# A change to a kernel

A Trainium2 kernel in raw Bass. Each change is traced through the code before it is run; then its result is given, and at the end why.

## The inputs

From the reference program:

~~~python
D_MODEL = 1024
BATCH = 1
SEQ = 1024
DEPTH = 2
DEC_BATCH = 8
DEC_SEQ = 8
PAST_LEN = 2048
PAGE_SIZE = 128
N_EVEN = (DEPTH + 1) // 2
N_ODD = DEPTH // 2
HEAD_DIM = 64
NSA_HEADS = 8
NSA_KV_HEADS = 2
NSA_GROUP = NSA_HEADS // NSA_KV_HEADS
CMP_BLOCK = 64
SEL_BLOCK = CMP_BLOCK
CMP_HIDDEN = 64
SEL_TOPK = 16
NSA_WINDOW = 512
SEL_FORCE = 1.0e4
SSM_HEADS = 8
SSM_HEAD_DIM = 64
SSM_D_INNER = SSM_HEADS * SSM_HEAD_DIM
SSM_GROUPS = 2
SSM_STATE = 128
SSM_CONV = 4
SSM_CHUNK = 128
SSM_CONV_DIM = SSM_D_INNER + 2 * SSM_GROUPS * SSM_STATE
SWA_HEADS = 16
SWA_KV_HEADS = 2
SWA_GROUP = SWA_HEADS // SWA_KV_HEADS
SWA_WINDOW = 128
FFN_HIDDEN = -(-8 * D_MODEL // (3 * 256)) * 256
Q_BLK = 128
RMS_EPS = 1e-6
NSA_WIDTH = NSA_HEADS * HEAD_DIM
NSA_KV_WIDTH = 2 * NSA_KV_HEADS * HEAD_DIM
EVEN_SPLITS = (NSA_WIDTH, NSA_KV_WIDTH, NSA_KV_WIDTH, NSA_KV_WIDTH, 3 * NSA_HEADS, SSM_D_INNER, SSM_CONV_DIM, SSM_HEADS)
EVEN_PROJ = sum(EVEN_SPLITS)
F32 = jnp.float32
~~~

The reference program's inputs, by name, type and shape:

~~~text
x_prompt: float32 [1, 1024, 1024]
x_sample: float32 [8, 8, 1024]
cache_nsa_cmp_kv: float32 [1, 160, 128, 2, 2, 64]
cache_nsa_slc_kv: float32 [1, 160, 128, 2, 2, 64]
state_nsa_win_kv: float32 [1, 8, 512, 2, 2, 64]
state_ssm: float32 [1, 8, 8, 64, 128]
state_ssm_conv: float32 [1, 8, 3, 1024]
state_swa_kv: float32 [1, 8, 128, 2, 2, 64]
page_table: int32 [8, 16]
norm_mix: float32 [2, 1024]
norm_ffn: float32 [2, 1024]
norm_final: float32 [1024]
w_in_even: float32 [1, 1024, 2848]
w_out_even: float32 [1, 1024, 1024]
cmp_pe_k: float32 [1, 64, 64]
cmp_w1_k: float32 [1, 64, 64, 64]
cmp_w2_k: float32 [1, 64, 64]
cmp_pe_v: float32 [1, 64, 64]
cmp_w1_v: float32 [1, 64, 64, 64]
cmp_w2_v: float32 [1, 64, 64]
ssm_conv_w: float32 [1, 4, 1024]
ssm_conv_b: float32 [1, 1024]
ssm_dt_bias: float32 [1, 8]
ssm_a_log: float32 [1, 8]
ssm_d: float32 [1, 8]
ssm_norm: float32 [1, 512]
w_in_odd: float32 [1, 1024, 1280]
w_out_odd: float32 [1, 1024, 1024]
swa_sinks: float32 [1, 16]
w_gate_up: float32 [2, 1024, 5632]
w_down: float32 [2, 2816, 1024]
~~~

## The kernel

This version passes the check below. Parts that the changes do not touch are left out, as marked.

~~~python
from contextlib import ExitStack
import numpy as np
import concourse.bass as bass
from concourse import mybir
F32 = mybir.dt.float32
F32R = mybir.dt.float32r
I32 = mybir.dt.int32
ALU = mybir.AluOpType
ACT = mybir.ActivationFunctionType
AX_X = mybir.AxisListType.X
P = 128
HALF = 64
D_MODEL = 1024
KC = D_MODEL // P
SEQ = 1024
NB = 8
DL = 8
TS = NB * DL
T = SEQ + TS
PT = SEQ // P
NT = PT + 1
# ... lines 22 to 26 left out
G = 2
# ... lines 28 to 35 left out
SH = 8
# ... lines 37 to 54 left out
WCOL = 256
# ... lines 56 to 142 left out
        self.engine, self.sem, self.n = engine, sem, 0
# ... lines 144 to 147 left out
def build(nc, d, const):
    ctx = ExitStack()
    with ctx:
# ... lines 151 to 153 left out
        def sem(name):
            if name not in sems:
                sems[name] = ctx.enter_context(nc.semaphore(name))
            return sems[name]
# ... lines 158 to 174 left out
        def at(start, *shape, parts=P):
            size = int(np.prod(shape))
            v = arena[0:parts, start:start + size]
            if len(shape) == 2:
                v = v.rearrange("p (a b) -> p a b", a=shape[0])
            if len(shape) == 3:
                v = v.rearrange("p (a b c) -> p a b c", a=shape[0], b=shape[1])
            if len(shape) == 4:
                v = v.rearrange("p (a b c e) -> p a b c e", a=shape[0], b=shape[1], c=shape[2])
            return v
        xT = at(x0, KC, T)
        hT = at(h0, KC, T)
        kv2 = 4096
# ... lines 188 to 203 left out
        ident = sb("ident", [P, P])
        ones = sb("ones", [P, P])
        cols = sb("cols", [P, 84])
        row40 = sb("row40", [1, 40])
# ... lines 208 to 212 left out
        rtok = sb("rtok", [P, NT])
# ... lines 214 to 216 left out
        gd = sb("gd", [P, NT, 32])
        gates = gd[:, :, 0:24]
        sinks = sb("sinks", [P, R1, G])
        sink_col = sb("sink_col", [P, 1])
# ... lines 221 to 225 left out
        ps = ctx.enter_context(nc.psum_tensor("ps", [P, 8, 512], F32))
# ... lines 227 to 243 left out
        for m in range(1, 3):
            c = COL_KV + m * WCOL
            panels.append(lambda w, c=c: [(w[:, :, :], w_in0[:, :, c:c + WCOL])])
        for m in range(4):
            c = COL_X + m * WCOL
            panels.append(lambda w, c=c: [(w[:, :, :], w_in0[:, :, c:c + WCOL])])
        def query_panel(src, heads, rp):
            def pieces(w):
                out = []
                for r in range(2):
                    for g in range(G):
                        c = (g * heads + 2 * rp + r) * HD
                        out.append((w[:, :, r * P + g * HD:r * P + g * HD + HD], src[:, :, c:c + HD]))
# ... lines 257 to 260 left out
        for m in range(2):
            c = COL_Z + m * WCOL
            panels.append(lambda w, c=c: [(w[:, :, :], w_in0[:, :, c:c + WCOL])])
        PROJ0 = len(panels)
        dense = []
        def out_panel0(m):
            src = d["w_out_even"][0]
            def pieces(w):
                n = slice(m * WCOL, (m + 1) * WCOL)
                out = [(w[g * HD:(g + 1) * HD, 0:R0, :],
                        src[g * 256:(g + 1) * 256, n].rearrange("(r e) n -> e r n", e=HD)) for g in range(G)]
                return out + [(w[:, R0:, :], src[512:1024, n].rearrange("(c p) n -> p c n", p=P))]
            return pieces
        def out_panel1(m):
            src = d["w_out_odd"][0]
            def pieces(w):
                n = slice(m * WCOL, (m + 1) * WCOL)
                return [(w[g * HD:(g + 1) * HD, :, :],
                         src[g * 512:(g + 1) * 512, n].rearrange("(r e) n -> e r n", e=HD)) for g in range(G)]
            return pieces
        def down_cols(f, e):
            return KC * WCOL // (e - f)
        def ffn_panels(l):
            for kind, f, e in FSTEPS:
# ... lines 285 to 289 left out
                for c in range(0, D_MODEL, n):
# ... lines 291 to 303 left out
        w_kv0 = at(w0 - 256, KC, WCOL + 32)
# ... lines 305 to 352 left out
        LANDED = 32
        ROWS = (1 + PT + 80, 48)
        xg = [at(o, m + SHIFT, 256) for o, m in zip((kv0, kv0 + 2176), ROWS)]
# ... lines 356 to 362 stand in the diff
        conv_out = at(3072, 1, 1024, parts=(NB + 1) * XPAD)[:, 0]
        rows84 = at(40192, 1, P, parts=84)[:, 0]
        sinkx = at(40320, 1, P, parts=1)[:, 0]
# ... lines 366 to 369 left out
        pe_hid = cst[:, 712:714]
# ... lines 371 to 375 left out
        adt = cst[:, 624:624 + NT * SH].rearrange("p (i h) -> p i h", h=SH)
# ... lines 377 to 385 left out
        m_de = [small[:, 8 * k:8 * k + 8] for k in range(2)]
        m_all = [small[:, 16 + 8 * k:24 + 8 * k] for k in range(2)]
        s0_in = at(z0, NB, 4, SN)
# ... lines 389 to 401 stand in the diff
            "w2_in": [(w2[0:HD, 0], d["cmp_w2_k"][0]), (w2[HD:, 0], d["cmp_w2_k"][0]),
                      (w2[0:HD, 1], d["cmp_w2_v"][0]), (w2[HD:, 1], d["cmp_w2_v"][0])],
            "pe_in": [(xg[0][b * BLK:(b + 1) * BLK, 1 + PT, kv * P + g * HD:kv * P + (g + 1) * HD], d[n][0])
# ... lines 405 to 413 left out
        def load(e, name, after=None):
            if after:
                e.wait_ge(stage_end, END[after])
            for dst, src in loads[name]:
                e.dma_start(dst, src).then_inc(sem(name), 16)
        def loaded(e, name):
            e.wait_ge(sem(name), 16 * len(loads[name]))
        stores = [0]
        def store(e, dst, src):
            stores[0] += 1
            e.dma_start(dst, src).then_inc(stored, 16)
        def rows(x):
            return x.rearrange("t a g e -> t (a g e)")
        def tile_n(i):
            return P if i < PT else TS
        def toks(i):
            return slice(i * P, i * P + tile_n(i))
        rs_flat = rstd[:].rearrange("p a b -> p (a b)")[:, 0:T]
        PIECES = [("kv", m, i) for m in range(3) for i in range(NT)]
        for kind, units in (("x", XC), ("q", R0), ("z", R0)):
            PIECES += [(kind, u, j) for u in range(units) for j in range(len(SPLIT))]
        FIRST = {kind: [p[0] for p in PIECES].index(kind) for kind in ("kv", "x", "q", "z")}
        def piece_bank(p):
            return 4 + p % 4 if p < FIRST["q"] else 6 + p % 2
        def by_act(p):
            kind, _, i = PIECES[p]
            return kind in "xqz" or kind == "kv" and i % 2 == 0
        def evictions(p):
            return sum(by_act(o) == by_act(p) for o in range(p + 1))
# ... lines 443 to 451 stand in the diff
            e.wait_ge(sem(f"front_{engine}"), FRONT_STEPS[engine].index(name) + 1)
        def x_loaded(e, i):
            e.wait_ge(sem(f"x_in{(i + 1) // 2}"), 16 if i == 0 else 32)
        class Pieces:
# ... lines 456 to 460 left out
            def one(self):
# ... lines 462 to 467 left out
                if before:
                    piece_evicted(pe, before[-1])
                out = ps[:, piece_bank(p)]
                for k in range(KC):
                    if kind == "kv":
                        n = WCOL if u else WCOL + 32
                        mm = nc.tensor.matmul(out[0:tile_n(i), 0:n], hT[:, k, toks(i)], self.w[:, k, 0:n],
                                              start=k == 0, stop=k == KC - 1)
                    else:
                        a, b = SPLIT[i]
                        mm = nc.tensor.matmul(out[:, 0:b - a], self.w[:, k, u % 2 * P:(u % 2 + 1) * P], hT[:, k, a:b],
                                              start=k == 0, stop=k == KC - 1)
                mm.then_inc(sem("piece"), 1)
                if kind in "xqz" and u % 2 == 1 and i == len(SPLIT) - 1 or kind == "kv" and i == NT - 1:
                    self.E.free_panel(sem("piece"), p + 1)
# ... lines 483 to 488 stand in the diff
                    self.n += 1
                    if by_act(p) != self.act:
                        continue
                    self.e.wait_ge(sem("piece"), p + 1)
                    done = sem("piece_out_act" if self.act else "piece_out_dve")
                    copy = nc.scalar.copy if self.act else nc.vector.tensor_copy
                    src = ps[:, piece_bank(p)]
                    if kind in "xqz":
                        a, b = SPLIT[i]
                        src = src[:, 0:b - a]
# ... lines 499 to 507 stand in the diff
                        copy(zT[:, u, a:b], src).then_inc(done, 1)
                    elif b > SEQ:
                        copy(xbc[:, u, XPAD + a:XPAD + SEQ], src[:, 0:SEQ - a])
                        copy(tail[:, u, :, XPAD:], src[:, SEQ - a:].rearrange("p (b t) -> p b t", b=NB)).then_inc(done, 1)
                    else:
                        copy(xbc[:, u, XPAD + a:XPAD + b], src).then_inc(done, 1)
        def front_pe(pe, E):
            loaded(pe, "ident_in")
            piece = Pieces(pe, E)
# ... lines 517 to 561 stand in the diff
            step_wait(pe, "dve", "adt")
            nc.tensor.matmul(ps[:, 2, 192:192 + PT * SH], causal, adt[:, 0:PT].rearrange("p i h -> p (i h)"),
                             start=True, stop=True)
            nc.tensor.matmul(ps[0:TS, 2, 256:256 + SH], causal8, adt[0:TS, PT], start=True, stop=True)\
                .then_inc(sem("front_pe"), 1)
            piece(4)
            step_wait(pe, "dve", "tails")
            keys_pe(pe, 0)
            piece(4)
            values_pe(pe, 0)
            piece(5)
            step_wait(pe, "dve", "blocks0")
# ... lines 574 to 581 left out
            step_wait(pe, "dve", "packed")
            for c in range(XC):
                mm = nc.tensor.transpose(ps[0:27, 4 + c // 4, (c % 4) * P:(c % 4 + 1) * P], conv_pack[:, c], ident[:])
            mm.then_inc(sem("front_pe"), 1)
            step_wait(pe, "dve", "blocks1")
# ... lines 587 to 607 left out
        def keys_pe(pe, batch):
            m = ROWS[batch]
            step_wait(pe, "act", f"hidden{batch}")
# ... lines 611 to 616 left out
            mm.then_inc(sem("front_pe"), 1)
        def values_pe(pe, batch):
            first, last = BATCH[batch]
            step_wait(pe, "dve", f"keys{batch}")
            for s in range((last - first) // NPAGE):
                mm = nc.tensor.transpose(ps[0:NCB, 2 + s // 4, (s % 4) * P:(s % 4 + 1) * P],
                                         vcT[batch][:, s * NCB:(s + 1) * NCB], ident[:])
            mm.then_inc(sem("front_pe"), 1)
        def front_dve(dve, E):
            v, ch = nc.vector, E.chain
# ... lines 627 to 673 stand in the diff
            v.tensor_copy(dtok[:, 0:PT, 8:16], ps[:, 2, 192:192 + PT * SH].rearrange("p (i h) -> p i h", h=SH))
            v.tensor_copy(dtok[0:TS, PT, 8:16], ps[0:TS, 2, 256:256 + SH])
            v.memset(xbc[:, :, 0:XPAD], 0.0)
            v.tensor_copy(tail[:, :, :, 0:XPAD], ps[:, 2, 0:192].rearrange("p (c b k) -> p c b k", c=XC, b=NB))\
                .then_inc(sem("front_dve"), 1)
# ... lines 679 to 686 left out
            step_wait(dve, "pe", "conv_out_tr")
            for h in range(2):
                i = v.tensor_copy(conv_out[:, h * 512:(h + 1) * 512], ps[0:27, 4 + h])
            i.then_inc(sem("front_dve"), 1)
            ssm_dve(dve, E)
        def softplus_dve(dve, E):
# ... lines 693 to 695 left out
            ch(v.tensor_tensor(x, gd[:, :, 24:32], dt_bias.unsqueeze(1).to_broadcast([P, NT, SH]), ALU.add))
            ch(v.tensor_scalar(e, x, -1.0, None, ALU.mult))
            v.tensor_tensor(e, e, x, ALU.max).then_inc(sem("front_dve"), 1)
            v.tensor_scalar(dt, x, 0.0, None, ALU.max)
            step_wait(dve, "act", "exp_dt")
            ch(v.tensor_scalar(e2, e, 2.0, None, ALU.add))
            ch(v.reciprocal(e2, e2))
# ... lines 703 to 709 left out
            v.scalar_tensor_tensor(out=adt, in0=dt, scalar=-1.0, in1=a_exp.unsqueeze(1).to_broadcast([P, NT, SH]),
                                   op0=ALU.mult, op1=ALU.mult).then_inc(sem("front_dve"), 1)
        def conv_parts(c):
            for part in range(2):
                out = acc[c % 2][:, 0:SEQ] if part == 0 else acc[c % 2][:, SEQ:].rearrange("p (b t) -> p b t", b=NB)
                taps = [xbc[:, c, k:k + SEQ] if part == 0 else tail[:, c, :, k:k + DL] for k in range(CONV)]
                yield out, taps
        def taps_dve(dve, E, c):
            v = nc.vector
            dve.wait_ge(sem("conv_first"), c + 1)
            v.tensor_copy(conv_pack[:, c, 0:XPAD], xbc[:, c, SEQ:SEQ + XPAD])
            i = v.tensor_copy(conv_pack[:, c, XPAD:27].rearrange("p (b k) -> p b k", b=NB), tail[:, c, :, DL:DL + XPAD])
            if c == XC - 1:
                i.then_inc(sem("front_dve"), 1)
            for k in range(1, CONV):
                w = cols[:, CONV_W + k * XC + c:CONV_W + k * XC + c + 1]
# ... lines 726 to 730 left out
        def keys_dve(dve, E, batch):
            v = nc.vector
            m, (first, last) = ROWS[batch], BATCH[batch]
            step_wait(dve, "pe", f"w2{batch}")
# ... lines 735 to 737 left out
            if batch == 0:
                v.tensor_copy(kcp.rearrange("p (n b) -> p n b", b=2), got[:, 0, 1:1 + PT])
                for b in range(2):
                    v.tensor_copy(vcp.rearrange("p (h n b) -> p h n b", h=8, b=2)[:, :, :, b],
                                  got[:, 1, 1:1 + PT, 1 - b].unsqueeze(1).to_broadcast([P, 8, PT]))
            for b in range(2):
                i = v.tensor_copy(vcT[batch].rearrange("p (n b) -> p n b", b=2)[:, :, b], got[:, 1, r:r + n, 1 - b])
            i.then_inc(sem("front_dve"), 1)
        def values_dve(dve, E, batch):
            s0, s1 = BATCH[batch][0] // NPAGE, BATCH[batch][1] // NPAGE
            step_wait(dve, "pe", f"values{batch}")
            for k, s in enumerate(range(s0, s1, 4)):
                e = min(s + 4, s1)
# ... lines 751 to 756 stand in the diff
            nc.scalar.activation(small[:, 63:64], eps_c[:], ACT.Sqrt)
            evict = Evict(act, True)
            def root(i):
                n = tile_n(i)
                x_loaded(act, i)
                E.chain(nc.scalar.activation(sq_junk[0:n], xin[i][0:n], ACT.Square, accum_out=rtok[0:n, i:i + 1]))
# ... lines 763 to 781 stand in the diff
            for p in range(NT, FIRST["x"]):
                evict()
                if p == 2 * NT - 4:
                    loaded(act, "table_in")
# ... lines 786 to 792 left out
            piece_evicted(act, NT - 2)
# ... lines 794 to 796 left out
            step_wait(act, "dve", "tails")
            for c in range(XC):
                evict(3)
                piece_evicted(act, FIRST["x"] + 3 * c + 2)
                for out, taps in conv_parts(c):
                    i = nc.scalar.activation(out, taps[0], ACT.Identity, scale=cols[:, CONV_W + c:CONV_W + c + 1],
                                             bias=cols[:, CONV_B + c:CONV_B + c + 1])
# ... lines 804 to 813 left out
        def hidden_act(act, batch):
            act.wait_ge(sem("w1_used"), (batch + 1) * W1_CHUNKS)
            step_wait(act, "dve", "pe_hid")
            for kv in range(2):
                i = nc.scalar.activation(hid[batch][:, kv], ps[:, kv, 0:2 * ROWS[batch]], ACT.Gelu_apprx_tanh,
                                         bias=pe_hid[:, kv:kv + 1])
# ... lines 820 to 822 left out
        def lay_rows(E, dst, src):
            E.chain(nc.gpsimd.tensor_copy(by_element(dst), src.rearrange("p i (k g e) -> p (i k) g e", k=2, g=G)))
# ... lines 825 to 831 left out
            for i in range(p, p + n, SHIFT):
                lay_rows(E, page_rows(batch, i, SHIFT), page_rows(batch, i + SHIFT, SHIFT))
        def front_pool(pool, E):
# ... lines 835 to 842 stand in the diff
            pool.dma_start(rows(d["cmp_prompt"][0, 0]).rearrange("(i p) n -> p i n", p=P), cmp_raw)\
                .then_inc(sem("conv_stored"), 16)
            pool.dma_start(d["cmp_sample"][0].rearrange("b t a g e -> (b t) (a g e)"), cmp_new).then_inc(sem("conv_stored"), 16)
# ... lines 846 to 858 left out
            piece_evicted(pool, 3 * NT - 1)
            piece_evicted(pool, 3 * NT - 2)
            store(pool, rows(d["slc_prompt"][0, 0]).rearrange("(i p) n -> p i n", p=P), kvt[:, 0:PT, 0:256])
            store(pool, d["slc_sample"][0].rearrange("b t a g e -> (b t) (a g e)"), kvt[0:TS, PT, 0:256])
            store(pool, rows(d["win_prompt"][0, 0]).rearrange("(i p) n -> p i n", p=P), kvt[:, 4:PT, 256:512])
            for b in range(NB):
                store(pool, rows(d["win_sample"][0, b])[WIN0 - DL:], kvt[b * DL:(b + 1) * DL, PT, 256:512])
# ... lines 866 to 875 left out
            step_wait(pool, "dve", "conv_out")
# ... lines 877 to 907 left out
        def front_sp(sp, weights):
            load(sp, "ident_in")
            for i in range(NT):
                src = d["x_prompt"][0, i * P:(i + 1) * P] if i < PT else d["x_sample"].rearrange("b t n -> (b t) n")
                sp.dma_start(xin[i][0:tile_n(i)], src).then_inc(sem(f"x_in{(i + 1) // 2}"), 16)
                if i == 2:
                    weights(1)
            loaded(sp, "table_in")
# ... lines 916 to 922 stand in the diff
            cache_pages(sp, 0, 42, 53)
            cache_pages(sp, 0, 64, 72)
            weights(SLOTS + 2)
# ... lines 926 to 931 left out
            load(sp, "ssm_state_in")
            load(sp, "cmp_bias_in")
            weights(PROJ0)
            sp.wait_ge(sem("piece"), len(PIECES))
            load(sp, "bias_in")
        def order_of(c):
            return 0 if c == PT else c + 1
        def ssm_pe(pe, E, piece):
            def before(c):
                n, t, k = tile_n(c), toks(c), order_of(c)
# ... lines 942 to 944 left out
                for j in range(4):
                    nc.tensor.transpose(ps[0:n, 0, j * P:(j + 1) * P], xc[:, j, t], ident[:])
                for g in range(G):
                    nc.tensor.transpose(ps[0:n, 1, g * P:(g + 1) * P], xc[:, 4 + g, t], ident[:])
                    nc.tensor.matmul(ps[0:n, 1, 256 + g * P:256 + g * P + n], xc[:, 4 + g, t], xc[:, 6 + g, t],
                                     start=True, stop=True)
                if c == PT:
                    nc.tensor.matmul(ps[0:TS, 1, 320:328], last_tok, dtok[0:TS, PT, 8:16], start=True, stop=True)
                    for h in range(SH):
                        j = h // 2
                        nc.tensor.matmul(ps[h % 2 * HD:(h % 2 + 1) * HD, 1, 448 + 8 * j:456 + 8 * j],
                                         adt[0:TS, PT, h:h + 1].to_broadcast([TS, HD]), own_seq, start=True, stop=True)
                for h in range(SH):
                    mm = nc.tensor.matmul(ps[:, 2 + h // 4, (h % 4) * n:(h % 4 + 1) * n],
                                          adt[0:n, c, h:h + 1].to_broadcast([n, P]), causal if c < PT else causal8,
# ... lines 960 to 964 left out
            step_wait(pe, "dve", "conv_out")
            loaded(pe, "ssm_state_in")
# ... lines 967 to 969 left out
            for b in range(NB + 1):
                if b < NB:
                    for j in range(4):
                        mm = nc.tensor.transpose(ps[:, 4 * (1 - b % 2), j * P:(j + 1) * P], s0_in[:, b, j], ident[:])
# ... lines 974 to 985 left out
            step_wait(pe, "dve", "own_rows")
# ... lines 987 to 1019 left out
            for j in range(4):
                mm = nc.tensor.transpose(ps[:, 4, j * P:(j + 1) * P], m_st[:, 2 * j:2 * j + 2], ident[:])
            mm.then_inc(sem("front_pe"), 1)
        def scores_pe(pe):
            for p in range(FIRST["z"] - 2, FIRST["z"]):
                piece_evicted(pe, p)
            for i in range(PT):
                for r in range(R0):
                    for g in range(G):
                        o = (i * R0 + r) * PCB
                        half = slice(g * HD, (g + 1) * HD)
                        mm = nc.tensor.matmul(ps[:, 6 + g, o:o + PCB], qT[half, r, toks(i)], kcp[half], start=True, stop=True)
            mm.then_inc(sem("front_pe"), 1)
            step_wait(pe, "dve", "kc_added")
        def ssm_dve(dve, E):
# ... lines 1035 to 1089 left out
            i.then_inc(sem("front_dve"), 1)
# ... lines 1091 to 1109 left out
            step_wait(dve, "pe", "final_tr")
            v.tensor_copy(s0t, ps[:, 4]).then_inc(sem("front_dve"), 1)
        def scores_dve(dve):
            loaded(dve, "cmp_bias_in")
            dve.wait_ge(sem("conv_stored"), 64)
            step_wait(dve, "pe", "kc_scores")
# ... lines 1116 to 1118 left out
            i.then_inc(sem("front_dve"), 1)
        def scores_max_dve(dve, E):
            v, ch = nc.vector, E.chain
            step_wait(dve, "dve", "kc_added")
# ... lines 1123 to 1125 left out
            v.tensor_tensor(s3, s3, cm.unsqueeze(2).to_broadcast([P, 64, PCB]), ALU.subtract).then_inc(sem("front_dve"), 1)
        def scores_p_dve(dve, E):
            v, ch = nc.vector, E.chain
            s3 = sc.rearrange("p i (h n) -> p (i h) n", n=PCB)
            step_wait(dve, "act", "kc_exp")
# ... lines 1131 to 1137 left out
            v.tensor_tensor(s3, s3, cden.unsqueeze(2).to_broadcast([P, 64, PCB]), ALU.mult).then_inc(sem("front_dve"), 1)
        def ssm_act(act, E, evict):
# ... lines 1140 to 1155 left out
            for b in range(NB):
# ... lines 1157 to 1159 left out
                nc.scalar.copy(s0t, ps[:, 4 * (1 - b % 2)]).then_inc(sem("s0t_ready"), 1)
# ... lines 1161 to 1163 left out
            for c in range(PT):
# ... lines 1165 to 1167 left out
                if c == 3:
                    step_wait(act, "dve", "kc_max")
# ... lines 1170 to 1174 left out
        def ssm_pool(pool, E):
# ... lines 1176 to 1179 left out
            step_wait(pool, "dve", "final")
# ... lines 1181 to 1234 left out
        def window_load(e, b):
            src = d["state_nsa_win_kv"][0, b].rearrange("(j p) a g e -> p j a (g e)", p=P)
            for h, dst in enumerate((win_k[b], win_v[b])):
                e.dma_start(dst, src[:, :, h]).then_inc(sem(f"win_in{SEQ_SLOT[b]}"), 16)
        def attn_pe(pe, E):
            step_wait(pe, "dve", "final")
# ... lines 1241 to 1250 left out
            step_wait(pe, "dve", "kc_p")
            for i in range(PT):
                mm = nc.tensor.transpose(ps[:, 6 + i // 4, (i % 4) * P:(i % 4 + 1) * P], sc[:, i], ident[:])
            mm.then_inc(sem("front_pe"), 1)
# ... lines 1255 to 1282 left out
            def compressed(ri):
                r, i, _ = UNITS[2 * ri]
                if ri == 0:
                    step_wait(pe, "dve", "pc")
# ... lines 1287 to 1340 left out
        def attn_dve(dve, E):
# ... lines 1342 to 1346 left out
            step_wait(dve, "pe", "turned")
            for k in range(2):
                i = v.tensor_copy(pcT[:, 4 * k:4 * k + 4], ps[:, 6 + k].rearrange("p (i t) -> p i t", i=4))
            i.then_inc(sem("front_dve"), 1)
# ... lines 1351 to 1416 left out
        def attn_act(act, E):
            act.wait_ge(sem("kt_tr"), 2)
            nc.scalar.copy(kW, ps[:, 3:6].rearrange("p b c -> p (b c)")[:, 0:T]).then_inc(sem("kt_w"), 1)
# ... lines 1420 to 1429 left out
            def base(ri):
                r, i, _ = UNITS[2 * ri]
                act.wait_ge(sem("at_cmp"), ri + 1)
                nc.scalar.copy(oN[:, r, toks(i)], ps[:, 6 + ri % 2, 256:384]).then_inc(sem("at_base"), 1)
            def factors(ri):
# ... lines 1435 to 1437 left out
                nc.scalar.copy(fac[ri % 2], ps[:, 6 + ri % 2, 2 * P:4 * P]).then_inc(sem("at_fac"), 1)
# ... lines 1439 to 1518 left out
        def dec_sp(sp):
            step_wait(sp, "pe", "turned")
# ... lines 1521 to 1562 left out
        def dec_pe(pe, E):
# ... lines 1564 to 1574 left out
            done = [0]
# ... lines 1576 to 1582 left out
            def turn_keys(b, j):
# ... lines 1584 to 1588 left out
                for i in range(4):
                    src = page_k[b][:, 4 * j + i] if j < 4 else win_k[b][:, i]
# ... lines 1591 to 1608 left out
            def values(bp):
                pe.wait_ge(sem("dt_e"), bp + 1)
                for j in range(6):
                    bank = group("p", bp, j)
                    if j < 5:
                        for i in range(4):
                            src = ds[:, 8 * j + 2 * i:8 * j + 2 * i + 2].rearrange("p a b -> p (a b)") if j < 4 \
# ... lines 1616 to 1645 left out
            def turn_out(bp):
                pe.wait_ge(sem("dt_ob"), bp + 1)
                bank = group("o", bp, 0)
                nc.tensor.transpose(bank[:, 0:P], ob_dec[bp % 2], ident[:]).then_inc(sem("dt_tr"), 1)
# ... lines 1650 to 1709 left out
        def dec_act(act, E):
# ... lines 1711 to 1737 left out
            nc.scalar.activation(rs_flat, rs_flat, ACT.Exp, scale=-0.5).then_inc(sem("dt_ce"), 1)
# ... lines 1739 to 1773 left out
        def dec_dve(dve, E):
# ... lines 1775 to 1789 left out
            v.tensor_tensor(pc, pc, m4.unsqueeze(2).to_broadcast([P, 4, NCB]), ALU.subtract).then_inc(sem("dt_dve"), 1)
# ... lines 1791 to 1795 left out
            v.tensor_tensor(pc, pc, d4.unsqueeze(2).to_broadcast([P, 4, NCB]), ALU.mult).then_inc(sem("dt_dve"), 1)
# ... lines 1797 to 1813 left out
            v.tensor_tensor(sel_bd, imp.unsqueeze(1).to_broadcast([P, 4, NCB]),
                            pair_own.unsqueeze(2).to_broadcast([P, 4, NCB]), ALU.mult).then_inc(sem("dt_dve"), 1)
# ... lines 1816 to 1826 left out
            for bp in range(NB // 2):
# ... lines 1828 to 1830 left out
                if bp == NPAIR - 1:
                    dve.wait_ge(sem("dt_pv"), 2)
                    v.tensor_tensor(last_bias.rearrange("p a (b c) -> p a b c", c=BLK),
                                    dec_off.unsqueeze(1).unsqueeze(1).to_broadcast([P, NCB // 2, 2, BLK]),
                                    selb[:, bp, 0:NCB].rearrange("p (a b) -> p a b", b=2).unsqueeze(3)
                                    .to_broadcast([P, NCB // 2, 2, BLK]), ALU.add).then_inc(sem("dt_bias"), 1)
# ... lines 1837 to 1906 left out
        def split_unit(pe, E, s, n, w_of, x_of, before=None):
# ... lines 1908 to 1917 left out
        def lead_pair(pe, E, w_of, x_of, before, between=None, first=None):
# ... lines 1919 to 1976 left out
        def sums_act(act, E):
            act.wait_ge(sem("sums"), E.after("sums", 2) + 1)
            E.chain(nc.scalar.activation(rs_flat[:, 0:SEQ], ps[:, 6:8].rearrange("p b c -> p (b c)"), ACT.Ln,
                                         scale=1.0 / D_MODEL, bias=eps_c[:]))
            nc.scalar.activation(rs_flat[:, 0:SEQ], rs_flat[:, 0:SEQ], ACT.Exp, scale=-0.5).then_inc(sem("rs_done"), 1)
            act.wait_ge(sem("sums"), E.count["sums"])
            E.chain(nc.scalar.activation(rs_flat[:, SEQ:], ps[:, 6, 0:TS], ACT.Ln, scale=1.0 / D_MODEL, bias=eps_c[:]))
            nc.scalar.activation(rs_flat[:, SEQ:], rs_flat[:, SEQ:], ACT.Exp, scale=-0.5).then_inc(sem("rs_done"), 1)
        def token_sums_act(act, E):
# ... lines 1986 to 1989 left out
            nc.scalar.activation(rtok[0:TS, PT:], rtok[0:TS, PT:], ACT.Exp, scale=-0.5).then_inc(sem("rtok_done"), 1)
        def residual_act(act, E, g0):
            for u in range(KC):
                act.wait_ge(sem("x_new"), E.after("x_new") + 1)
                g = cols[:, g0 + u:g0 + u + 1]
                nc.scalar.activation(h_hi[u], xT[:, u], ACT.Copy, scale=g).then_inc(sem("h_hi"), 1)
# ... lines 1996 to 2050 left out
        def cast_out(act, l, p):
            k = OUT_ORDER[l][p]
            act.wait_ge(sem("o_hi"), l * KC + p)
            nc.scalar.copy(o_hi[l][k], o_of[l](k)).then_inc(sem("o_hi"), 1)
# ... lines 2055 to 2099 left out
        def ffn_act(act, E):
            sums_act(act, E)
            for kind, k, _ in FSTEPS:
                if kind == "up":
# ... lines 2104 to 2106 left out
                    nc.scalar.copy(a_hi[k % FG], a_raw[k % FG]).then_inc(sem("hidden_hi"), 1)
# ... lines 2108 to 2169 left out
        def proj1_act(act, E):
# ... lines 2171 to 2179 left out
            nc.scalar.copy(kT1[:, 0:SEQ], ps[:, 6:8].rearrange("p b c -> p (b c)")).then_inc(sem("kt1"), 1)
            act.wait_ge(sem("kt1_tr"), 2)
            nc.scalar.copy(kT1[:, SEQ:], ps[:, 6, 0:TS]).then_inc(sem("kt1"), 1)
        def proj1_dve(dve, E):
# ... lines 2184 to 2186 left out
            for kind, r in Q_UNITS:
# ... lines 2188 to 2195 left out
                for i in range(1, NT, 2):
                    E.unit_wait(1)
                    v.tensor_scalar(kvt1[:, i], ps[:, 3, 0:WCOL], rtok[:, i:i + 1], None, ALU.mult).then_inc(unit_free[1], 1)
# ... lines 2199 to 2317 left out
        def swa_copy(e, copy, u, ii):
# ... lines 2319 to 2321 left out
            src = ps[:, 4 + ii].rearrange("p (k t) -> p k t", k=4)
            dst = pt1[u % 2][:, 4 * ii:4 * ii + 4]
            if U1[u][1] == 0 and ii == 0:
                src, dst = src[:, 1::2], dst[:, 1::2]
            copy(dst, src).then_inc(sem(f"sw_copied{ii}"), 1)
        def swa_dve(dve, E):
# ... lines 2328 to 2335 left out
            for n in range(N1 + 4):
# ... lines 2337 to 2340 left out
                if u is not None:
                    after_attn(dve, "exp", u + 1)
                    dn = den6[u % 6]
                    v.reciprocal(dn, dn).then_inc(sem("at_s"), 1)
                if n == SAMPLE_SUM:
# ... lines 2346 to 2349 left out
                    v.reciprocal(dn, dn).then_inc(sem("sd_dve"), 1)
# ... lines 2351 to 2375 left out
        def sample_dve(dve, E, kind, from8, bank):
# ... lines 2377 to 2388 left out
            else:
                for g in range(G):
                    half = slice(g * HD, (g + 1) * HD)
                    src = from8[half].rearrange("p b (g r t) -> p b g r t", g=G, r=R1)
                    for b4 in range(2):
                        dst = oT1[half, :, SEQ + 32 * b4:SEQ + 32 * (b4 + 1)].rearrange("p r (b t) -> p b r t", b=4)
                        i = v.tensor_copy(dst, src[:, 4 * b4:4 * b4 + 4, g])
            i.then_inc(sem("sw_scored"), 1)
            if kind == "new":
# ... lines 2398 to 2401 left out
                v.tensor_scalar(es, m, -1.0, sink_col[:], ALU.mult, ALU.add).then_inc(sem("sd_dve"), 1)
        def swa_act(act, E):
            for n in range(N1 + 4):
# ... lines 2405 to 2408 left out
                if u is not None:
# ... lines 2410 to 2412 left out
                    nc.scalar.copy(fac1[u % 2], ps[:, 6 + u % 2, 256:512]).then_inc(sem("at_oT"), 1)
# ... lines 2414 to 2591 left out
        def store_sp(sp):
            for i in range(NT):
                sp.wait_ge(sem("y_half0"), i + 1)
                sp.wait_ge(sem("y_half1"), i + 1)
                dst = d["y_prompt"][0, toks(i)] if i < PT else d["y_sample"].rearrange("b t n -> (b t) n")
                sp.dma_start(dst, yo[i][0:tile_n(i)]).then_inc(sem("y_stored"), 16)
# ... lines 2598 to 2660 left out
        def _(sp):
            sent = [0]
            def weights(upto):
                while sent[0] < upto:
# ... lines 2665 to 2667 left out
                    for dst, src in panels[n](wp[n % SLOTS] if n else w_kv0):
                        sp.dma_start(dst, src).then_inc(w_ready[n % SLOTS], 16)
                    sent[0] += 1
            dense_sent = [0]
            def dense_weights(upto):
                while dense_sent[0] < upto:
# ... lines 2674 to 2678 left out
                    for dst, src in dense[n](w):
                        sp.dma_start(dst, src).then_inc(sem("w_end") if last else wd_ready[n % WSLOTS], 16)
# ... lines 2681 to 2722 left out
~~~

## The check

Each version is built for the chip and then run in the instruction-level simulator with its race detector on. The run must end, and the outputs must be finite and agree with the reference within bounds. A version can fail by a data race, a semaphore race, a deadlock, NaN or inf, wrong values, a read of memory that it has not written, or a refusal by the build. The simulator fills memory that was never written with NaN and refuses most reads of bytes that still belong to an earlier tile.

## Change 1, to the kernel above

~~~diff
--- before.py
+++ after.py
@@ -356,7 +356,6 @@
         cmp_raw = at(0, PT, 256)
         xraw = at(31488, KC, T)
         xin = [at(i * D_MODEL if i < 4 else 26368 + (i - 4) * D_MODEL, D_MODEL, 1)[:, :, 0] for i in range(NT)]
-        xn = [at(kv2 + k * D_MODEL, D_MODEL, 1)[:, :, 0] for k in range(2)]
         sq_junk = at(kv2 + 2 * D_MODEL, D_MODEL, 1)[:, :, 0]
         w1c = [at(s * 2 * EQ * HD, 2, EQ, HD) for s in range(W1SLOTS)]
         conv_in = blocks[0:NB * XPAD, NB * NCB:]
@@ -389,13 +388,13 @@
         m_bd = [at(kv0 + g * 1024, NB, SN, parts=TS) for g in range(G)]
         free_b = b0 + R0 * T
         loads = {
-            "setup_in": [(rows84[0:16], d["norm_mix"].rearrange("l (c p) -> (l c) p", p=P)),
+            "gains_in": [(rows84[0:16], d["norm_mix"].rearrange("l (c p) -> (l c) p", p=P)),
                          (rows84[16:32], d["norm_ffn"].rearrange("l (c p) -> (l c) p", p=P)),
                          (rows84[32:40], d["norm_final"].rearrange("(c p) -> c p", p=P)),
                          (rows84[40:44], d["ssm_norm"][0].rearrange("(c p) -> c p", p=P)),
                          (rows84[44:76], d["ssm_conv_w"][0].rearrange("k (c p) -> (k c) p", p=P)),
-                         (rows84[76:84], d["ssm_conv_b"][0].rearrange("(c p) -> c p", p=P)),
-                         (row40[0:1, 0:16], d["swa_sinks"]), (row40[0:1, 16:24], d["ssm_d"]),
+                         (rows84[76:84], d["ssm_conv_b"][0].rearrange("(c p) -> c p", p=P))],
+            "setup_in": [(row40[0:1, 0:16], d["swa_sinks"]), (row40[0:1, 16:24], d["ssm_d"]),
                          (row40[0:1, 24:32], d["ssm_dt_bias"]), (row40[0:1, 32:40], d["ssm_a_log"])],
             "ident_in": [(ident[:], const["ident"])],
             "table_in": [(table[:], d["page_table"].rearrange("b n -> (b n)").rearrange("(a n) -> a n", a=1))],
@@ -443,9 +442,9 @@
         def piece_evicted(e, p):
             e.wait_ge(sem("piece_out_act" if by_act(p) else "piece_out_dve"), evictions(p))
         FRONT_STEPS = {
-            "pe": ["rows", "sink_row", "conv_tail", "w20", "values0", "w21", "values1", "conv_out_tr", "kc_scores", "final_tr",
+            "pe": ["gains", "sink_row", "norm_rows", "conv_tail", "w20", "values0", "w21", "values1", "conv_out_tr", "kc_scores", "final_tr",
                    "turned"],
-            "dve": ["ones", "sink_in", "cols", "abs_dt", "adt", "pe_hid", "tails", "keys0", "blocks0", "packed",
+            "dve": ["ones", "cols", "sink_in", "a_log", "abs_dt", "adt", "h_normed", "pe_hid", "tails", "keys0", "blocks0", "packed",
                     "keys1", "blocks1", "conv_out", "own_rows", "kc_added", "kc_max", "kc_p", "final", "pc"],
             "act": ["exp_dt", "hidden0", "hidden1", "kc_exp"]}
         def step_wait(e, engine, name):
@@ -483,6 +482,10 @@
         class Evict:
             def __init__(self, e, act):
                 self.e, self.act, self.n = e, act, 0
+            def normed(self, dst, src, factor):
+                if self.act:
+                    return nc.scalar.activation(dst, src, ACT.Copy, scale=factor)
+                return nc.vector.tensor_scalar(dst, src, factor, None, ALU.mult)
             def __call__(self, count=1):
                 for _ in range(count):
                     p, (kind, u, i) = self.n, PIECES[self.n]
@@ -499,9 +502,10 @@
                     if kind == "kv":
                         n = tile_n(i)
                         dst = kvt[0:n, i, (u - 1) * 256:u * 256] if u else cmp_raw[:, i] if i < PT else cmp_new
+                        self.e.wait_ge(sem("rtok_inv"), i + 1)
                         if u == 0:
-                            copy(gd[0:n, i], src[0:n, WCOL:WCOL + 32])
-                        copy(dst, src[0:n, 0:WCOL]).then_inc(done, 1)
+                            self.normed(gd[0:n, i], src[0:n, WCOL:WCOL + 32], rtok[0:n, i:i + 1])
+                        self.normed(dst, src[0:n, 0:WCOL], rtok[0:n, i:i + 1]).then_inc(done, 1)
                     elif kind == "q":
                         nc.scalar.mul(qT[:, u, a:b], src, HD ** -0.5).then_inc(done, 1)
                     elif kind == "z":
@@ -517,45 +521,42 @@
             def raw_pe(i):
                 n = tile_n(i)
                 x_loaded(pe, i)
-                if i:
-                    pe.wait_ge(sem("x_raw"), i)
+                if i >= 2:
+                    pe.wait_ge(sem("x_raw"), 2 * (i - 1))
+                    pe.wait_ge(sem("h_tile"), 2 * (i - 1))
                 for c in range(KC):
-                    mm = nc.tensor.transpose(ps[:, 2 + c // 4, (c % 4) * n:(c % 4 + 1) * n],
+                    mm = nc.tensor.transpose(ps[:, 2 * (i % 2) + c // 4, (c % 4) * n:(c % 4 + 1) * n],
                                              xin[i][0:n, c * P:(c + 1) * P], ident[0:n, 0:n])
                 mm.then_inc(sem("raw_tr"), 1)
-            def normed_pe(i):
-                n = tile_n(i)
-                pe.wait_ge(sem("x_normed"), i + 1)
-                if i:
-                    pe.wait_ge(sem("h_tile"), i)
-                for c in range(KC):
-                    mm = nc.tensor.transpose(ps[:, c // 4, (c % 4) * n:(c % 4 + 1) * n],
-                                             xn[i % 2][0:n, c * P:(c + 1) * P], ident[0:n, 0:n])
-                mm.then_inc(sem("normed_tr"), 1)
-            for step in range(NT + 2):
-                if step == 1:
-                    normed_pe(0)
+            for step in range(NT + 1):
                 if step < NT:
                     raw_pe(step)
-                if 2 <= step <= NT:
-                    normed_pe(step - 1)
+                if step == 0:
+                    loaded(pe, "gains_in")
+                    nc.tensor.transpose(ps[:, 7, 0:84], rows84, ident[0:84, 0:84]).then_inc(sem("front_pe"), 1)
                 if step == 1:
                     loaded(pe, "setup_in")
                     step_wait(pe, "dve", "ones")
-                    nc.tensor.transpose(ps[:, 6, 0:84], rows84, ident[0:84, 0:84])
-                    nc.tensor.matmul(ps[:, 6, 128:168], ones[0:1, :], row40[0:1, :], start=True, stop=True)\
+                    nc.tensor.matmul(ps[:, 6, 128:168], ones[0:1, :], row40[0:1, :], start=True, stop=True)
+                    step_wait(pe, "dve", "sink_in")
+                    nc.tensor.matmul(ps[:, 6, 256:257], sinkx, ones[0:1, 0:1], start=True, stop=True)\
                         .then_inc(sem("front_pe"), 1)
-                    step_wait(pe, "dve", "sink_in")
-                    nc.tensor.matmul(ps[:, 7, 0:1], sinkx, ones[0:1, 0:1], start=True, stop=True)\
-                        .then_inc(sem("front_pe"), 1)
-                if step >= 2:
-                    pe.wait_ge(sem("h_tile"), step - 1)
+                if step:
+                    pe.wait_ge(sem("h_tile"), 2 * step)
                     piece()
             piece(FIRST["x"] - NT)
+            piece_evicted(pe, FIRST["x"] - 4)
+            pe.wait_ge(sem("x_raw"), 2 * NT)
+            for i in range(NT):
+                n = tile_n(i)
+                mm = nc.tensor.transpose(ps[:, (2, 3, 7)[i // 4], (i % 4) * P:(i % 4) * P + n],
+                                         rtok[0:n, i:i + 1].to_broadcast([n, P]), ident[0:n, 0:n])
+            mm.then_inc(sem("front_pe"), 1)
             loaded(pe, "front_in")
             pe.wait_ge(sem("rows_laid"), 1)
             for q in range(W1_CHUNKS):
                 hidden_pe(pe, q)
+            step_wait(pe, "dve", "h_normed")
             loaded(pe, "conv_in")
             for c in range(XC):
                 nc.tensor.transpose(ps[:, 2, c * 24:(c + 1) * 24], conv_in[:, c * P:(c + 1) * P], ident[0:24, 0:24])
@@ -627,47 +628,56 @@
             v.memset(eps_c[:], EPS)
             v.memset(ones[:], 1.0).then_inc(sem("front_dve"), 1)
             v.memset(gd[:, PT], 0.0)
-            def setup():
+            def gains():
+                step_wait(dve, "pe", "gains")
+                v.tensor_copy(cols[:], ps[:, 7, 0:84]).then_inc(sem("front_dve"), 1)
+                step_wait(dve, "dve", "cols")
+            def sinks_in():
                 loaded(dve, "setup_in")
                 v.tensor_copy(sinkx.rearrange("p (h t) -> p h t", t=DL),
                               row40[0:1, 0:16].unsqueeze(2).to_broadcast([1, 16, DL])).then_inc(sem("front_dve"), 1)
+            def setup():
                 step_wait(dve, "pe", "sink_row")
-                v.tensor_copy(cols[:], ps[:, 6, 0:84])
                 v.tensor_scalar(sinks[:], ps[:, 6, 128:144].rearrange("p (g r) -> p r g", g=G), -1.0, None, ALU.mult)
                 for h2 in range(2):
                     half = slice(h2 * HD, (h2 + 1) * HD)
                     v.tensor_copy(d_col[half, :], ps[half, 6, 144 + h2:152:2])
                 v.tensor_copy(dt_bias, ps[:, 6, 152:160])
                 v.tensor_copy(a_exp, ps[:, 6, 160:168])
-                ch(v.tensor_copy(sink_col[:], ps[:, 7, 0:1]))
+                ch(v.tensor_copy(sink_col[:], ps[:, 6, 256:257]))
                 dve.sem_inc(sem("front_dve"), 1)
             evict = Evict(dve, False)
-            for step in range(NT + 2):
+            for step in range(NT + 1):
+                if step == 0:
+                    gains()
                 if step < NT:
                     i, n = step, tile_n(step)
-                    dve.wait_ge(sem("rtok"), i + 1)
-                    if i >= 2:
-                        dve.wait_ge(sem("normed_tr"), i - 1)
-                    ch(v.reciprocal(rtok[0:n, i:i + 1], rtok[0:n, i:i + 1]))
-                    v.tensor_scalar(xn[i % 2][0:n], xin[i][0:n], rtok[0:n, i:i + 1], None, ALU.mult)\
-                        .then_inc(sem("x_normed"), 1)
-                if step == 0:
-                    setup()
-                if 1 <= step <= NT:
-                    i, n = step - 1, tile_n(step - 1)
-                    dve.wait_ge(sem("normed_tr"), i + 1)
-                    for h in range(2):
+                    dve.wait_ge(sem("raw_tr"), i + 1)
+                    for h in (1, 0):
+                        if h == 0:
+                            dve.wait_ge(sem("x_raw"), 2 * i + 1)
                         g = cols[:, gain("mix") + 4 * h:gain("mix") + 4 * h + 4]
                         mm = v.tensor_tensor(hT[:, 4 * h:4 * h + 4, toks(i)],
-                                             ps[:, h, 0:4 * n].rearrange("p (c t) -> p c t", c=4),
+                                             ps[:, 2 * (i % 2) + h, 0:4 * n].rearrange("p (c t) -> p c t", c=4),
                                              g.unsqueeze(2).to_broadcast([P, 4, n]), ALU.mult)
-                    mm.then_inc(sem("h_tile"), 1)
-                if step >= 2:
+                        mm.then_inc(sem("h_tile"), 1)
+                    if i == 0:
+                        sinks_in()
+                    dve.wait_ge(sem("rtok"), i + 1)
+                    v.reciprocal(rtok[0:n, i:i + 1], rtok[0:n, i:i + 1]).then_inc(sem("rtok_inv"), 1)
+                    if i == 0:
+                        setup()
+                if step:
                     evict()
             piece_evicted(dve, NT - 1)
             piece_evicted(dve, NT - 2)
             softplus_dve(dve, E)
             evict(FIRST["x"] - NT)
+            step_wait(dve, "pe", "norm_rows")
+            for k in range(KC):
+                v.tensor_tensor(hT[:, k, 0:SEQ], hT[:, k, 0:SEQ], ps[:, 2:4].rearrange("p b c -> p (b c)"), ALU.mult)
+                i = v.tensor_tensor(hT[:, k, SEQ:], hT[:, k, SEQ:], ps[:, 7, 0:TS], ALU.mult)
+            i.then_inc(sem("front_dve"), 1)
             dve.wait_ge(sem("w1_used"), W1_CHUNKS)
             v.tensor_copy(pe_hid, ps[:, 0:2, 0]).then_inc(sem("front_dve"), 1)
             step_wait(dve, "pe", "conv_tail")
@@ -751,6 +761,7 @@
                 i = nc.vector.tensor_copy(vc[:, s:e, :], ps[0:NCB, 2 + k, 0:(e - s) * P].rearrange("p (b c) -> p b c", b=e - s))
             i.then_inc(sem("front_dve"), 1)
         def front_act(act, E):
+            load(act, "gains_in")
             load(act, "table_in")
             load(act, "setup_in")
             step_wait(act, "dve", "ones")
@@ -763,19 +774,21 @@
                 nc.scalar.activation(rtok[0:n, i:i + 1], rtok[0:n, i:i + 1], ACT.Sqrt, scale=1.0 / D_MODEL, bias=eps_c[0:n])\
                     .then_inc(sem("rtok"), 1)
             root(0)
-            for step in range(NT + 2):
+            for step in range(NT + 1):
                 if step < NT:
                     i, n = step, tile_n(step)
                     act.wait_ge(sem("raw_tr"), i + 1)
                     for h in range(2):
-                        mm = nc.scalar.copy(xraw[:, 4 * h:4 * h + 4, toks(i)],
-                                            ps[:, 2 + h, 0:4 * n].rearrange("p (c t) -> p c t", c=4))
-                    mm.then_inc(sem("x_raw"), 1)
+                        if h:
+                            act.wait_ge(sem("h_tile"), 2 * i + 1)
+                        nc.scalar.copy(xraw[:, 4 * h:4 * h + 4, toks(i)],
+                                       ps[:, 2 * (i % 2) + h, 0:4 * n].rearrange("p (c t) -> p c t", c=4))\
+                            .then_inc(sem("x_raw"), 1)
                 if step + 1 < NT:
                     root(step + 1)
-                if step >= 2:
+                if step:
                     evict()
-            step_wait(act, "dve", "cols")
+            step_wait(act, "dve", "a_log")
             nc.scalar.activation(a_exp, a_exp, ACT.Exp)
             step_wait(act, "dve", "abs_dt")
             nc.scalar.activation(soft[1], soft[1], ACT.Exp, scale=-1.0).then_inc(sem("front_act"), 1)
@@ -835,8 +848,7 @@
             load(pool, "front_in")
             load(pool, "conv_in")
             loaded(pool, "front_in")
-            pool.wait_ge(sem("normed_tr"), NT)
-            pool.wait_ge(sem("x_raw"), NT)
+            pool.wait_ge(sem("x_raw"), 2 * NT)
             pool.dma_start(d["x_spill"], xraw.rearrange("p c t -> p (c t)")).then_inc(sem("x_spilled"), 16)
             piece_evicted(pool, NT - 1)
             piece_evicted(pool, NT - 2)
@@ -916,7 +928,8 @@
             cache_pages(sp, 0, 0, 8)
             weights(2)
             cache_pages(sp, 0, 8, 22)
-            sp.wait_ge(sem("normed_tr"), NT)
+            sp.wait_ge(sem("raw_tr"), NT)
+            sp.wait_ge(sem("rtok"), NT)
             cache_pages(sp, 0, 22, 42)
             weights(SLOTS)
             sp.wait_ge(sem("x_spilled"), 16)
~~~

### Trace

1. Hunks in order.
 - `xn` (kv2, two 1024-word tiles) is deleted.
 - `setup_in` splits into `gains_in` (six pieces into `rows84`) and `setup_in` (four into `row40`).
 - `FRONT_STEPS` gains pe `gains`, `norm_rows` and dve `a_log`, `h_normed`; `cols` moves before `sink_in`.
 - `Evict` gets `normed`. kv evictions wait on `rtok_inv` and scale by `rtok`.
 - `front_pe`: raw tiles alternate banks 0,1 and 2,3; gains go to bank 7, sinks to bank 6; `rtok` is transposed into banks 2, 3, 7; the `h_normed` wait is new.
 - `front_dve`: `hT` is gain times raw x, and is scaled in place later.
 - `front_act`: the copies are counted singly and alternate with DVE.
 - Pool waits `x_raw` 18; SP waits `raw_tr` and `rtok` at NT.

2. Step counts. DVE increments `front_dve` at ones 1, the cols copy 2, sinkx 3, setup's `sem_inc` 4, abs_dt 5, adt 6, the last `hT` multiply 7, pe_hid 8, tails 9. The list has these names in this order. PE: gains 1, the sink matmul 2, the last rtok transpose 3, conv_tail 4. The old single increment after `row40` is gone, and `sink_row` now covers both bank 6 matmuls. ACT's wait before `a_exp` is now `a_log`, the increment after `a_exp` is written. The counts agree.

3. Load split. `loaded` uses 16 times the list length: 96 for gains, 64 for setup. ACT issues both. PE waits `gains_in` before transposing `rows84`; DVE and PE wait `setup_in` before reading `row40`. Each has its own semaphore. Two semaphores go (`x_normed`, `normed_tr`) and two come (`gains_in`, `rtok_inv`), so the number does not grow.

4. First trip: can PE, ACT and DVE lock each other?
 - PE transposes tile 0 into banks 0,1 (`raw_tr`=1), then gains into bank 7.
 - DVE waits `gains`, copies cols, waits on its own increment, waits `raw_tr` 1, and reads bank 1 (h=1): `h_tile`=1.
 - ACT reads bank 0 (h=0): `x_raw`=1, then waits `h_tile`>=1 and reads bank 1: `x_raw`=2.
 - DVE waits `x_raw`>=1 and reads bank 0: `h_tile`=2.
 - DVE writes sinkx, waits `rtok` 1 (root(0) precedes ACT's loop), inverts, then waits `sink_row`.
 - PE at step 1 does tile 1 without a slot wait into banks 2,3, then both bank 6 matmuls; its `sink_in` wait is already served.
 No cycle. ACT and DVE never share a bank: each second read waits for the other's first.

5. Middle trip, i=4. PE waits `x_raw`>=6 and `h_tile`>=6, so tile 2 has left banks 0,1. It transposes, waits `h_tile`>=8 (tiles 0 to 3), and runs piece 3 in bank 7. DVE at step 4 handles tile 4, waits `rtok` 5 (root(4) is at ACT's step 3), sends `rtok_inv`=5, and evicts piece 3. ACT at step 4 handles its copies and root(5), then skips piece 3, which is odd. At step 5 it evicts piece 4 and needs `rtok_inv`>=5, given at DVE step 4. No wait points forward in a cycle.
 Last trip, step 9: no raw tile, `h_tile`>=18, piece 8. Pieces number 9, and 18 more make 27 = FIRST["x"]. Both evict loops also count 9 then 18.

6. Bank reuse by early pieces. Bank 6: piece 2 at PE step 3 follows `h_tile`>=6, so DVE's setup reads came earlier on its strict FIFO, and the chained `sink_col` copy closes the group. Bank 7: piece 3 follows cols, which DVE waited on itself. Two `start=True` matmuls share bank 6, but neither accumulates further, and clearing bits leaves data (the Trainium skill's PSUM page). No conflict.

7. `rtok` as an eviction factor. ACT uses `activation(..., ACT.Copy, scale=factor)`, where the skill's ScalarE page allows a per-partition pointer scale; DVE uses a `[P,1]` scalar. The VectorE page warns that a same-engine write followed directly by a pointer-scalar read was read stale with no semaphore between the two. Here the reciprocal increments `rtok_inv` and each kv eviction waits for it, DVE included. For piece 8 the slices are 64 partitions on both sides. `gd[:, PT]` is memset before DVE's increments, so ACT's write of its 64 rows is ordered through `rtok_inv` 9.

8. Does the earlier eviction overwrite unread x? `cmp_raw` is words 0 to 2047, which are `xin[0]` and `xin[1]`. Piece 0 (ACT step 1) writes words 0 to 255: tile 0's transposes ended at `raw_tr` 1 and its Square is chained on ACT. Piece 1 (DVE step 2) writes 256 to 511 after `raw_tr` 3 and `rtok` 3. Piece 5 (DVE step 6) writes into `xin[1]` after `rtok` 7. The old third reader, the `xn` product, is gone. Closed.

9. The removed `normed_tr` waits. SP's pages 22 to 42 need `xin` free. `raw_tr` 9 closes PE's reads and `rtok` 9 closes the chained Squares. DVE no longer reads `xin`. PE's ninth raw transpose still follows piece 6, as the ninth normed transpose did. Pool's spill reads `xraw`, complete at `x_raw` 18; root(8) precedes those copies on ACT. `cache_pages` and the exact destinations are left out, but the old protected readers are all covered.

10. `norm_rows` transposes. Input is `rtok[0:n,i]` broadcast to [n,128], so the output is [128,n], each row holding the tile's factors. Tiles 0 to 3 fill bank 2, 4 to 7 bank 3, tile 8 bank 7 columns 0 to 63. The stationary zero-step form is also used for `adt`; both operands sit in SBUF from partition 0, and the output is PSUM.
 Are the banks free? Tile 7 used banks 2,3: `x_raw` 18 and the earlier `h_tile` 18 close them. Bank 7 last held piece 23 (23%4=3), and FIRST["x"]-4 = 23. That piece is m=2, i=5, evicted by DVE after all nine reciprocals, so `rtok` is final. Pieces 24 to 26 sit in banks 4 to 6.

11. In-place scaling of `hT`. Could piece 26 still read it? DVE waits `norm_rows`, carried by a transpose issued after piece 26's matmuls; TensorE matmuls complete in program order (TensorE page). The prior DVE writes are ordered by `h_tile`, PE and back. For each k, in0 is SBUF, in1 PSUM: one PSUM input. The read of `ps[:, 2:4]` is 1024 contiguous words, matching SEQ, plus 64. The multiplies are single-pass and element-aligned.
 Meanwhile PE runs `hidden_pe` for batch 0, whose results are read from banks 0,1, freed by the same waits. The body of `hidden_pe` is left out. Only then does PE wait `h_normed`, before conv_tail touches bank 2 and before piece 27 touches bank 7 and reads `hT`.

12. Numbers. kv pieces use gain times x, scaled per token on output; x, q and z pieces use the scaled `hT`. No piece is scaled twice or left unscaled: the eviction factor sits only in the `kind == "kv"` branch, which ends at piece 26. `softplus_dve` reads `gd` after pieces 7 and 8 are evicted, already scaled.

13. Weighing. The riskiest new access is the overwrite of `hT` against PE's readers on both sides. `step_wait(dve, "pe", "norm_rows")` closes the earlier readers and `step_wait(pe, "dve", "h_normed")` the later ones. The remaining risk lies in omitted lines that may have leaned on removed waits. The forecast is a pass.

Verdict before the run: it passes the check (chance of passing: 86 in 100).

### Result

The version passed the check.

## Why change 1 passed

A near version failed with a data race:

~~~text
PsumBankConflict: PSUM bank conflict (core 0): PE WRITE(ps) and the earlier DVE READ(ps) both use PSUM bank 2, partitions 0-31, and nothing orders them: the earlier instruction is DVE instruction #87 and engine PE is only synchronized with DVE instructions through #71.
Prior Instruction I-20526 : DVE TensorTensor out=[dt.float32@arena_set+16320:[[48304, 128], [1, 1024]]] in=[dt.float32@arena_set+16320:[[48304, 128], [1, 1024]], dt.float32@ps_set+1024:[[4096, 128], [1, 1024]]] op=AluOpType.mult 
[cut]
~~~

From that version to this one:

~~~diff
--- before.py
+++ after.py
@@ -547,4 +547,5 @@
             piece(FIRST["x"] - NT)
             piece_evicted(pe, FIRST["x"] - 4)
+            pe.wait_ge(sem("x_raw"), 2 * NT)
             for i in range(NT):
                 n = tile_n(i)
@@ -556,4 +557,5 @@
             for q in range(W1_CHUNKS):
                 hidden_pe(pe, q)
+            step_wait(pe, "dve", "h_normed")
             loaded(pe, "conv_in")
             for c in range(XC):
@@ -564,5 +566,4 @@
             nc.tensor.matmul(ps[0:TS, 2, 256:256 + SH], causal8, adt[0:TS, PT], start=True, stop=True)\
                 .then_inc(sem("front_pe"), 1)
-            step_wait(pe, "dve", "h_normed")
             piece(4)
             step_wait(pe, "dve", "tails")
~~~

The easiest place to break is PSUM bank 2. After `norm_rows`, DVE multiplies `hT` in place by `ps[:, 2:4]` for eight values of `k`, while PE runs `hidden_pe` and then transposes `conv_in` into `ps[:, 2, c * 24:(c + 1) * 24]`. `step_wait(pe, "dve", "h_normed")` before those transposes holds PE until the last multiply has incremented `front_dve`.

The near version had that wait only after the conv-tail matmuls, before `piece(4)`. Its message fits: the earlier instruction, DVE #87, is a `TensorTensor` mult reading 1024 words from `ps_set+1024`, the start of bank 2 at 512 words a bank. PE was synchronized with DVE only through #71. The PE write is cut from the message; it is likely the first conv transpose. `step_wait(pe, "dve", "adt")` does not help, since it comes after the transposes and DVE computes `adt` before the multiplies.

The deciding rule is in the message: both engines use one bank and nothing orders them. The Trainium skill's PSUM page gives the chip's side: TensorE writing and VectorE reading one bank and quadrant at once raises a collision. The chip was not run.

The added `x_raw` wait is a lesser matter: DVE's own `x_raw` wait before `h_tile` 18 already orders the ACT reads of tile 7 in banks 2 and 3.

The trace in hindsight. The forecast was right. Step 11 decided it: PE waits `h_normed` "before conv_tail touches bank 2", which is the exact order the near version lacked. Step 13 names that wait too, though only for `hT`.

Step 7 is false in "`gd[:, PT]` is memset before DVE's increments": the memset follows the `ones` increment. It does precede the `rtok_inv` increments, so its ordering claim stands.

Step 9 rests partly on the left-out `cache_pages`, and step 11 leaves `hidden_pe` unseen. The pass settles both for the simulator, along with the doubt in step 13 about removed waits.

To carry over. When a change makes one engine read a PSUM bank that another engine refills later, check that the wait for the last read stands before the first new write to that bank, including small transposes, and not just before the next large consumer.
